# A change to a kernel

A Trainium2 kernel in Tile for eight cores. Each change is traced through the code before it is run; then its result is given, and at the end why.

## The inputs

From the reference program:

~~~python
D_MODEL = 1024
BATCH = 1
SEQ = 512
DEPTH = 2
GRID_W = 64
CTX_LEN = 256
N_MIXERS = 2
N_A = (DEPTH + 1) // 2
N_B = DEPTH // 2
MLA_HEADS = 8
QK_NOPE = 128
QK_ROPE = 64
V_DIM = 128
QK_DIM = QK_NOPE + QK_ROPE
Q_LORA = 384
KV_LORA = 256
ROPE_THETA = 10000.0
Q_BLOCK = 128
GM_CHUNK = 128
GM_GROUPS = 8
GM_HALF = 2 * D_MODEL
GM_GROUP_DIM = GM_HALF // GM_GROUPS
FFN_HIDDEN = 4 * D_MODEL
N_MOD = 6
EPS = 1e-6
kernel_name = "hybrid_mla_gmlp_prefix_dit"
_drawn_inputs = setup_float32
def setup_float32(seed: int = 0) -> dict:
    key = jax.random.key(0)
    ks = jax.random.split(key, 32)
    D = D_MODEL
    def nrm(k, shape, scale):
        return jax.random.normal(k, shape, jnp.float32) * scale
    def gain(k, shape):
        return 1.0 + 0.05 * jax.random.normal(k, shape, jnp.float32)
    return {
        "x": nrm(ks[0], (BATCH, SEQ, D), 1.0),
        "c": nrm(ks[1], (BATCH, D), 1.0),
        "ctx": nrm(ks[2], (BATCH, CTX_LEN, D), 1.0),
        "c_ctx": nrm(ks[3], (D,), 1.0),
        "ada_w": nrm(ks[4], (DEPTH, D, N_MOD * D), 0.5 * D ** -0.5),
        "ada_b": nrm(ks[5], (DEPTH, N_MOD * D), 0.01),
        "norm_mix_g": gain(ks[6], (DEPTH, D)),
        "norm_ffn_g": gain(ks[7], (DEPTH, D)),
        "mla_wq_a": nrm(ks[8], (N_A, D, Q_LORA), D ** -0.5),
        "mla_q_a_norm": gain(ks[9], (N_A, Q_LORA)),
        "mla_wq_b": nrm(ks[10], (N_A, Q_LORA, MLA_HEADS * QK_DIM), Q_LORA ** -0.5),
        "mla_wkv_a": nrm(ks[11], (N_A, D, KV_LORA + QK_ROPE), D ** -0.5),
        "mla_kv_a_norm": gain(ks[12], (N_A, KV_LORA)),
        "mla_wkv_b": nrm(ks[13], (N_A, KV_LORA, MLA_HEADS * (QK_NOPE + V_DIM)), KV_LORA ** -0.5),
        "mla_q_norm": gain(ks[14], (N_A, QK_DIM)),
        "mla_k_norm": gain(ks[15], (N_A, QK_DIM)),
        "mla_wo": nrm(ks[16], (N_A, MLA_HEADS * V_DIM, D), (MLA_HEADS * V_DIM) ** -0.5),
        "gm_w_in": nrm(ks[17], (N_B, D, 2 * GM_HALF), D ** -0.5),
        "gm_ln_g": gain(ks[18], (N_B, GM_HALF)),
        "gm_ln_b": nrm(ks[19], (N_B, GM_HALF), 0.02),
        "gm_ws": nrm(ks[20], (N_B, GM_GROUPS, GM_CHUNK, GM_CHUNK), GM_CHUNK ** -0.5),
        "gm_bs": gain(ks[21], (N_B, GM_GROUPS, GM_CHUNK)),
        "gm_w_out": nrm(ks[22], (N_B, GM_HALF, D), GM_HALF ** -0.5),
        "ffn_w1": nrm(ks[23], (DEPTH, D, FFN_HIDDEN), D ** -0.5),
        "ffn_w2": nrm(ks[24], (DEPTH, FFN_HIDDEN, D), FFN_HIDDEN ** -0.5),
    }
def setup_float32(seed=0):
    import zlib
    import numpy as np
    out = dict(_drawn_inputs(seed))
    spreads = {}
    factors = {'ctx': 5.172,
     'norm_mix_g': 3.273,
     'mla_q_a_norm': 8.0,
     'mla_kv_a_norm': 8.0,
     'mla_q_norm': 8.0,
     'mla_k_norm': 8.0,
     'gm_ln_g': 5.787,
     'gm_ln_b': 25.782,
     'gm_bs': 5.685,
     'norm_ffn_g': 4.388}
    for name, (base, spread) in spreads.items():
        noise = np.random.default_rng([zlib.crc32(name.encode()), seed]).standard_normal(out[name].shape)
        drawn = base * np.exp(spread * noise) if base else spread * noise
        out[name] = __import__('jax').numpy.asarray(drawn.astype(out[name].dtype))
    for name, factor in factors.items():
        out[name] = (out[name] * factor).astype(out[name].dtype)
    return out
def setup_inputs():
    return {k: jnp.asarray(v).astype(jnp.bfloat16) for k, v in setup_float32(0).items()}
~~~

## The kernel

This version passes the check below. Parts that the changes do not touch are left out, as marked.

~~~python
from contextlib import ExitStack
import numpy as np
import concourse.bass as bass
from concourse import mybir
BF = mybir.dt.bfloat16
F16 = mybir.dt.float16
F32 = mybir.dt.float32
I32 = mybir.dt.int32
AF = mybir.ActivationFunctionType
OP = mybir.AluOpType
AX = mybir.AxisListType
EPS = 1e-6
QSC = 1.0 / 16.0
def input_shard_spec():
    a = ("core_a", "core_b", "hbm")
    return {
        "ctx": (None, a, None),
        "c": (None, a),
        "c_ctx": (a,),
        "ada_w": (None, a, None),
        "ffn_w1": (None, None, a),
        "ffn_w2": (None, a, None),
# ... lines 23 to 30 left out
def _rope_table():
    tok = np.arange(512)
    row, col = (tok // 64).astype(np.float32), (tok % 64).astype(np.float32)
    inv = (np.float32(10000.0) ** (-np.arange(0, 32, 2, dtype=np.float32) / 32)).astype(np.float32)
    ar, ac = row[:, None] * inv[None], col[:, None] * inv[None]
    ang = np.concatenate([ar, ar, ac, ac], axis=-1)
    return np.concatenate([np.cos(ang).T, np.sin(ang).T], axis=0).astype(np.float32)
def _const_table():
    import ml_dtypes
    out = np.zeros((128, 384), np.float32)
    out[:, 0:128] = np.eye(128)
    e = np.eye(64)
    out[:, 128:256] = np.block([[e, e], [e, e]])
    p = np.zeros((64, 64))
    for j in range(64):
        p[j ^ 16, j] = 1
    out[0:64, 256:384] = np.concatenate([e, p], axis=1)
    return out.astype(ml_dtypes.bfloat16)
def kernel(tc, ins, outs):
    nc = tc.nc
    V, A, G, PE, SY = nc.vector, nc.scalar, nc.gpsimd, nc.tensor, nc.sync
    rope_d = nc.inline_tensor(_rope_table(), name="rope_tab")
    const_d = nc.inline_tensor(_const_table(), name="const_tab")
    ET = mybir.EngineType
    def dep(inst, on, why):
        tc.add_manual_dep(inst.ins, on.ins.name,
                          mybir.DependencyInfo(mybir.DependencyClass.Sync, mybir.DependencyReason.DATA), reason=why)
    with tc.sbuf_pool(name="wts", bufs=1) as wp, tc.sbuf_pool(name="work", bufs=2) as wk, \
# ... lines 59 to 61 left out
        def T(shape, dt, name):
            return wp.tile(shape, dt, name=name)
        def M(shape, dt, name, bufs=1):
            return mp.tile(shape, dt, name=name, bufs=bufs)
        def W(shape, dt, name):
            return wk.tile(shape, dt, name=name)
        def bank(name="bk"):
            return ps.tile([128, 512], F32, name=name, tag="bank", bufs=4)
        def dbank(name="db"):
            return ps.tile([128, 1024], F32, name=name, tag="dbank", bufs=2)
        m1r = T([128, 8, 32], F32, "m1r")
        m2r = T([128, 8, 32], F32, "m2r")
        m3r = T([128, 8, 48], F32, "m3r")
# ... lines 75 to 78 left out
        hr = [[[T([128, 8, 32, 4], F16, f"hr{i}{s}{h}") for h in range(2)] for s in range(2)] for i in range(2)]
        pr = [[[T([128, 8, 4, 32], BF, f"pr{i}{s}{h}") for h in range(2)] for s in range(2)] for i in range(2)]
# ... lines 81 to 89 left out
        ada1 = M([128, 2048], BF, "ada1")
        ada2 = M([128, 4096], BF, "ada2")
        xs = M([96, 1024], BF, "xs")
        ccol = M([128, 2], BF, "ccol")
        rows = M([37, 128], BF, "rows")
        rows2 = M([2, 192], BF, "rows2")
        brow = M([96, 128], BF, "brow")
# ... lines 97 to 101 left out
        tabo = M([128, 96], F32, "tabo")
        def kp(ap):
            return ap.rearrange("(k p) f -> p k f", p=128)
        def col(ap):
            return ap.rearrange("(p o) -> p o", o=1)
        V.memset(pesr[:], 0.0)
        with tc.collective(replica_groups=[list(range(8))], shared_outs=[t[:] for t in shared], sems=38) as cc, \
                tc.manual_schedule(engines={ET.PE, ET.Pool, ET.DVE, ET.Activation, ET.SP}):
            sem_i = [0]
            def bcast(out, in_, repeat=None, rearrange=None):
                s = cc.sems[sem_i[0]]
                sem_i[0] += 1
                kw = dict(repeat=repeat) if repeat else dict(rearrange=rearrange)
                inc = cc.remote_dma_broadcast_einops(out, in_, remote_sem=s, **kw)
                cc.wait_inc(s, inc, acquire=[out])
            def load(out, in_, gate=None):
                i = SY.dma_start(out=out, in_=in_)
                if gate is not None:
                    dep(i, gate, "load gate")
                return i
            A.dma_start(out=ccol[:, 0:1], in_=col(ins["c"][0]))
            A.dma_start(out=ada1[:, 0:1024], in_=ins["ada_w"][0, :, 0:1024])
            A.dma_start(out=ada1[:, 1024:2048], in_=ins["ada_w"][0, :, 1024:2048])
            A.preload_act_table_set("natural_log_exp_and_others")
            A.dma_start(out=cst[:], in_=const_d[:])
            pid = SY.partition_id()
            SY.dma_start(out=xs[0:32, :], in_=ins["x"][0, bass.ds(pid * 32, 32), :])
            SY.dma_start(out=xs[32:64, :], in_=ins["x"][0, bass.ds(pid * 32 + 256, 32), :])
            SY.dma_start(out=wa[:, 0:4, 384:704], in_=kp(ins["mla_wkv_a"][0])[:, 0:4, :])
            SY.dma_start(out=wa[:, 4:8, 384:704], in_=kp(ins["mla_wkv_a"][0])[:, 4:8, :])
            SY.dma_start(out=tabo[:, 0:32], in_=rope_d[:, bass.ds(pid * 32, 32)])
            SY.dma_start(out=tabo[:, 32:64], in_=rope_d[:, bass.ds(pid * 32 + 256, 32)])
            G.dma_start(out=ccol[:, 1:2], in_=col(ins["c_ctx"][:]))
            G.dma_start(out=xs[64:96, :], in_=ins["ctx"][0])
            G.dma_start(out=brow[:], in_=ins["ada_b"][:].rearrange("l (k p) -> (l k) p", p=128))
            G.dma_start(out=rows[0:16, :], in_=ins["norm_mix_g"][:].rearrange("l (k p) -> (l k) p", p=128))
            G.dma_start(out=rows[32:35, :], in_=ins["mla_q_a_norm"][0].rearrange("(k p) -> k p", p=128))
            G.dma_start(out=rows[35:37, :], in_=ins["mla_kv_a_norm"][0].rearrange("(k p) -> k p", p=128))
            G.dma_start(out=rows2[0:1, :], in_=ins["mla_q_norm"][:])
            G.dma_start(out=rows2[1:2, :], in_=ins["mla_k_norm"][:])
            G.dma_start(out=rows[16:32, :], in_=ins["norm_ffn_g"][:].rearrange("l (k p) -> (l k) p", p=128))
            idb = cst[:, 0:128]
            dupm = cst[:, 128:256]
            perm = cst[0:64, 256:384]
# ... lines 146 to 162 left out
            V.memset(tabo[64:128, 64:96], 0.0)
            def rstd_act(out, ms, scale):
                A.activation(out, ms, AF.Ln, bias=epsc[:], scale=scale)
                A.activation(out, out, AF.Exp, scale=-0.5)
            def warm(pool, n):
                p = pool()
                for _ in range(n):
                    PE.matmul(p[:], lhsT=onb[:], rhs=one5[:], start=True, stop=True)
# ... lines 171 to 176 left out
            V.tensor_tensor(cT[:], cf[:], ccol[:], OP.mult)
            idf = T([128, 128], F16, "idf")
            V.tensor_copy(idf[:], idb)
            pm = bank()
            for j in range(16):
                PE.matmul(pm[:, 2 * j:2 * j + 2], lhsT=ada1[:, 128 * j:128 * j + 128], rhs=cT[:], start=True, stop=True)
            pv = ps.tile([128, 1024], BF, name="pv", tag="bank", bufs=4)
# ... lines 184 to 190 left out
            load(wa[:, 0:4, 0:384], kp(ins["mla_wq_a"][0])[:, 0:4, :], gate=m1w)
            load(wa[:, 4:8, 0:384], kp(ins["mla_wq_a"][0])[:, 4:8, :])
            xj = M([96, 1024], BF, "xj")
            xss = M([96, 2], F32, "xss")
            A.activation(xj[:, 0:512], xs[:, 0:512], AF.Square, accum_out=xss[:, 0:1])
            V.tensor_tensor_reduce(out=xj[:, 512:1024], in0=xs[:, 512:1024], in1=xs[:, 512:1024], scale=1.0, scalar=0.0,
                                   op0=OP.mult, op1=OP.add, accum_out=xss[:, 1:2])
            V.tensor_scalar(xss[:, 1:2], xss[:, 1:2], 1.0 / 1024, EPS, OP.mult, OP.add)
            xrs = M([96, 1], F32, "xrs")
            A.activation(xrs[:], xss[:, 0:1], AF.Ln, bias=xss[:, 1:2], scale=1.0 / 1024)
            A.activation(xrs[:], xrs[:], AF.Exp, scale=-0.5)
            px = ps.tile([128, 8, 96], BF, name="px", tag="bank", bufs=4)
            for k in range(8):
                PE.transpose(px[:, k, :], xs[:, 128 * k:128 * k + 128], idb[0:96, 0:96])
            xT = T([128, 8, 96], BF, "xT")
            V.tensor_copy(xT[:], px[:])
            xdg = M([96, 96], F16, "xdg")
            V.tensor_scalar(xdg[:], idf[0:96, 0:96], xrs[:], None, OP.mult)
            prx = bank()
            PE.matmul(prx[:, 0:96], lhsT=onh1[0:96, :], rhs=xdg[:], start=True, stop=True)
            pv = ps.tile([128, 1024], BF, name="pv", tag="bank", bufs=4)
# ... lines 212 to 216 left out
            xr = M([128, 8, 96], F16, "xr")
            V.tensor_tensor(xr[:], xT[:], prx[:, 0:96].unsqueeze(1).broadcast_to([128, 8, 96]), OP.mult)
            V.tensor_copy(cols[:, 0:37], pv[:, 0:37])
            def rot_cols(eng, t, base, lo, hi):
                src = t[:, lo:hi, base:base + 64].rearrange("p k (g h i) -> p k g h i", g=2, h=2)
                dst = t[:, lo:hi, base + 64:base + 128].rearrange("p k (g h i) -> p k g h i", g=2, h=2)
                eng.tensor_scalar(dst[:, :, :, 0, :], src[:, :, :, 1, :], -1.0, None, OP.mult)
                eng.tensor_copy(dst[:, :, :, 1, :], src[:, :, :, 0, :])
            rot_cols(G, wa, 640, 0, 4)
            rot_cols(G, wa, 640, 4, 8)
            mixg = [cols[:, 8 * l:8 * l + 8] for l in range(2)]
            ffng = [cols[:, 16 + 8 * l:24 + 8 * l] for l in range(2)]
            qan, kvan = cols[:, 32:35], cols[:, 35:37]
            warm(bank, 5)
            m1 = T([128, 16, 3], F16, "m1")
            m1f = T([128, 16, 2], F32, "m1f")
            V.tensor_reduce(out=m1f[:].rearrange("p a b -> p (a b)"), in_=m1r[:].rearrange("p r f -> p f r"),
                            axis=AX.X, op=OP.add)
            g1f = T([128, 8, 2], F32, "g1f")
            V.scalar_tensor_tensor(g1f[:], m1f[:, 8:16, :], 1.0,
                                   mixg[0].unsqueeze(2).broadcast_to([128, 8, 2]), OP.add, OP.mult)
            hT = M([128, 8, 96], F16, "hT")
            for k in range(6, 8):
                A.activation(hT[:, k, 0:64], xr[:, k, 0:64], AF.Identity, bias=m1f[:, k, 0:1], scale=g1f[:, k, 0:1])
                A.activation(hT[:, k, 64:96], xr[:, k, 64:96], AF.Identity, bias=m1f[:, k, 1:2], scale=g1f[:, k, 1:2])
            gb1 = T([128, 2, 8, 2], F16, "gb1")
            V.tensor_copy(gb1[:, 0], g1f[:])
            V.tensor_copy(gb1[:, 1], m1f[:, 0:8, :])
            for lo in (0, 3):
                for i, op in ((0, OP.mult), (1, OP.add)):
                    src = xr if i == 0 else hT
                    V.tensor_tensor(hT[:, lo:lo + 3, 0:64], src[:, lo:lo + 3, 0:64],
                                    gb1[:, i, lo:lo + 3, 0:1].broadcast_to([128, 3, 64]), op)
                    V.tensor_tensor(hT[:, lo:lo + 3, 64:96], src[:, lo:lo + 3, 64:96],
                                    gb1[:, i, lo:lo + 3, 1:2].broadcast_to([128, 3, 32]), op)
            V.tensor_copy(cols[:, 38:40], pv[:, 38:40])
            V.tensor_copy(gcol[:], pv[0:64, 40:42])
            dupf = T([128, 128], F16, "dupf")
            V.tensor_copy(dupf[:], dupm)
            pg = bank()
            PE.matmul(pg[:, 0:2], lhsT=perm, rhs=gcol[:], start=True, stop=True)
            gpe = T([128, 2], F32, "gpe")
            V.tensor_copy(gpe[:], pg[:, 0:2])
            V.tensor_scalar(tabo[:], tabo[:], gpe[:, 1:2], None, OP.mult)
# ... lines 261 to 267 left out
            load(ada2[:, 0:2048], ins["ada_w"][0, :, 2048:4096])
            load(ada2[:, 2048:4096], ins["ada_w"][0, :, 4096:6144])
            pkv = bank()
            ko = (0, 1, 2, 6, 7, 3, 4, 5)
            for k in ko:
                for t in range(3):
                    PE.matmul(pkv[:, 96 * t:96 * t + 96], lhsT=wa[:, k, 384 + 128 * t:512 + 128 * t],
                              rhs=hT[:, k, :], start=(k == 0 and t == 0), stop=(k == 5 and t == 2))
            sqkv = M([128, 192], BF, "sqkv")
            A.activation(sqkv[:], pkv[:, 0:192], AF.Square)
            sqpe = M([64, 96], BF, "sqpe")
# ... lines 279 to 282 left out
            def qproj(t):
                for k in range(8):
                    PE.matmul(pq[:, 64 * t:64 * t + 64], lhsT=wa[:, k, 128 * t:128 * t + 128],
                              rhs=hT[:, k, 0:64], start=(k == 0), stop=(k == 7))
# ... lines 287 to 306 left out
            qproj(2)
            sqq = M([128, 192], BF, "sqq")
            A.activation(sqq[:], pq[:, 0:192], AF.Square)
            pn2 = bank()
            for t in range(3):
                PE.matmul(pn2[:, 0:64], lhsT=onb[:], rhs=sqq[:, 64 * t:64 * t + 64], start=(t == 0), stop=(t == 2))
            rq = M([128, 64], F32, "rq")
# ... lines 314 to 317 left out
                                               OP.mult, OP.mult)
            bcast(qr[:].rearrange("p r a b -> p r (a b)"), qs[:].rearrange("p a b -> p (a b)"),
                  repeat="R p f -> S p R f")
            def modulation(pool, w, nb, recv, lo, name):
                p = pool()
                for j in range(nb):
                    PE.matmul(p[:, j:j + 1], lhsT=w[:, 128 * j:128 * j + 128], rhs=cT[:, 0:1], start=True, stop=True)
                sm = T([128, nb], F32, name + "s")
                V.scalar_tensor_tensor(sm[:], bcol[:, lo:lo + nb], 0.125, p[:, 0:nb], OP.mult, OP.add)
                bcast(recv[:], sm[:], repeat="R p f -> S p R f")
            def modsum(nb, recv, name):
                m = T([128, nb], F32, name)
                V.tensor_reduce(out=m[:], in_=recv[:].rearrange("p r f -> p f r"), axis=AX.X, op=OP.add)
                return m
            modulation(bank, ada2, 32, m2r, 16, "m2")
            for j in range(4):
                load(wo[:, 2 * j:2 * j + 2, :], kp(ins["mla_wo"][0])[:, 2 * j:2 * j + 2, :], gate=qlast if j == 0 else None)
            def ffn_views(t, l):
                w1, w2 = kp(ins["ffn_w1"][l]), kp(ins["ffn_w2"][l])
                tv = t[:, 0:4, :].rearrange("p a b -> p (a b)").rearrange("p (k f) -> p k f", k=8)
                return tv, t[:, 4:8, :], w1, w2
# ... lines 339 to 354 left out
            def ktok(b, g):
                return kvr[:, :, b, 32 * g:32 * g + 32]
# ... lines 357 to 375 left out
            def qmm(pp, c0):
                for s in range(2):
                    for b in range(3):
                        PE.matmul(pp[:, 256 * s:256 * s + 256], lhsT=wqb[:, b, c0:c0 + 128],
                                  rhs=qr[:, :, b, 32 * s:32 * s + 32], start=(b == 0), stop=(b == 2))
# ... lines 381 to 401 left out
            def scores(t):
                S = dbank()
                for g in range(3):
                    PE.matmul(S[:, 256 * g:256 * g + 256], lhsT=qn[:, 128 * t:128 * t + 128],
                              rhs=kn[:, 256 * g:256 * g + 256], start=True, stop=False)
                    PE.matmul(S[:, 256 * g:256 * g + 256], lhsT=qp[:, 128 * t:128 * t + 128], rhs=ktok(2, g),
                              start=False, stop=True)
                Ss[t] = S
            def top(t):
                Sp = mp.tile([128, 768], F32, name="Sp", bufs=2)
                mx = wk.tile([128, 1], F32, name="mx")
                V.tensor_tensor_reduce(out=Sp[:], in0=Ss[t][:, 0:768], in1=rk[:], scale=1.0, scalar=-3.0e38,
                                       op0=OP.mult, op1=OP.max, accum_out=mx[:])
                nmx = wk.tile([128, 1], F32, name="nmx")
                V.tensor_scalar(nmx[:], mx[:], srq[:, t:t + 1], -1.0, OP.mult, OP.mult)
                Sps[t], nms[t] = Sp, nmx
            def expo(t):
                P = mp.tile([128, 768], F16, name="P", bufs=2)
                sm = wk.tile([128, 1], F32, name="sm")
                A.activation(P[:], Sps[t][:], AF.Exp, bias=nms[t][:], scale=srq[:, t:t + 1], accum_out=sm[:])
                Ps[t] = (P, sm)
            def normp(t):
                P, sm = Ps[t]
                V.reciprocal(sm[:], sm[:])
                V.tensor_scalar(P[:], P[:], sm[:], None, OP.mult)
            def flip(t):
                s, u = divmod(t, 2)
                if u == 0:
                    PTs[s] = mp.tile([128, 6, 256], F16, name="PT", bufs=2)
                pp = ps.tile([128, 6, 128], F16, name="pp", tag="bank", bufs=4)
                for b in range(6):
                    PE.transpose(pp[:, b, :], Ps[t][0][:, 128 * b:128 * b + 128], idf[:])
                return pp
            def unflip(t, pp):
                s, u = divmod(t, 2)
                V.tensor_copy(PTs[s][:, 0:3, 128 * u:128 * u + 128], pp[:, 0:3, :])
                A.copy(PTs[s][:, 3:6, 128 * u:128 * u + 128], pp[:, 3:6, :])
            def values(s):
                po = bank()
                for b in range(6):
                    PE.matmul(po[:, 0:256], lhsT=vv[:, b, :], rhs=PTs[s][:, b, :], start=(b == 0), stop=(b == 5))
                i = A.copy(osb[:, 256 * s:256 * s + 256], po[:, 0:256])
                bcast(orr[s][:], osb[:, 256 * s:256 * s + 256].rearrange("p (r t) -> p r t", r=8),
                      rearrange="R p S f -> S p R f")
                return i
# ... lines 447 to 497 left out
            def project(s):
                pw = bank()
                for b in range(8):
                    for h in range(8):
                        PE.matmul(pw[:, 32 * b:32 * b + 32], lhsT=wo[:, h, 128 * b:128 * b + 128], rhs=orr[s][:, h, :],
                                  start=(h == 0), stop=(h == 7))
                x1t = W([128, 8, 32], F32, "x1t")
                V.tensor_tensor(x1t[:], pw[:, 0:256].rearrange("p (a b) -> p a b", a=8),
                                m2[:, 0:8].unsqueeze(2).broadcast_to([128, 8, 32]), OP.mult)
                V.tensor_tensor(x1[s][:], x1t[:], xT[:, :, 32 * s:32 * s + 32], OP.add)
            project(0)
            g1 = values(1)
            load(w20[:, 2:3, :], w2d[:, 2:3, :], gate=g1)
            bk = [bank]
            class Norm:
                def __init__(self, s, x, gain, shift, dst):
                    self.s, self.x, self.gain, self.shift, self.dst = s, x, gain, shift, dst
                    self.sq = W([128, 8, 32], BF, "sq")
                def square(self, h):
                    A.activation(self.sq[:, 4 * h:4 * h + 4, :], self.x[:, 4 * h:4 * h + 4, :], AF.Square)
                def xgain(self):
                    self.xg = W([128, 8, 32], F32, "xg")
                    G.tensor_tensor(self.xg[:], self.x[:], self.gain.unsqueeze(2).broadcast_to([128, 8, 32]), OP.mult)
                def rstd_a(self):
                    pn = bk[0]()
                    for k in range(8):
                        PE.matmul(pn[:, 0:32], lhsT=onb[:], rhs=self.sq[:, k, :], start=(k == 0), stop=(k == 7))
                    r = W([128, 32], F32, "nr")
                    rstd_act(r[:], pn[:, 0:32], 1.0 / 1024)
                    self.r = r[:]
                def rstd_p1(self):
                    self.pn = pn = bk[0]()
                    for k in range(8):
                        PE.matmul(pn[0:32, 0:1], lhsT=self.sq[:, k, :], rhs=onb[:, 0:1], start=(k == 0), stop=(k == 7))
                    ms = W([32, 1], F32, "ms")
                    V.tensor_scalar(ms[:], pn[0:32, 0:1], 1.0 / 1024, EPS, OP.mult, OP.add)
                    rt = W([32, 1], F32, "rt")
                    G.tensor_tensor(rt[:], ms[:], half[0:32, 0:1], OP.pow)
                    self.rt = rt
                def diag(self):
                    self.dg = W([32, 32], F16, "dg")
                    V.tensor_scalar(self.dg[:], idf[0:32, 0:32], self.rt[:], None, OP.mult)
                def rstd_p2(self):
                    PE.matmul(self.pn[:, 64:96], lhsT=onh, rhs=self.dg[:], start=True, stop=True)
                    self.r = self.pn[:, 64:96]
                def send(self, h):
                    o = slice(4 * h, 4 * h + 4)
                    xn = W([128, 4, 32], F32, "xn")
                    V.tensor_tensor(xn[:], self.xg[:, o, :], self.r.unsqueeze(1).broadcast_to([128, 4, 32]), OP.mult)
                    hs = W([128, 32, 4], F16, f"hs{h}")
                    i = V.tensor_tensor(hs[:].rearrange("p t k -> p k t"), xn[:],
                                        self.shift[:, o].unsqueeze(2).broadcast_to([128, 4, 32]), OP.add)
                    bcast(self.dst[h][:].rearrange("p r t k -> p r (t k)"), hs[:].rearrange("p t k -> p (t k)"),
                          repeat="R p f -> S p R f")
                    return i
            def start_norm(n):
                n.square(0)
                n.square(1)
                n.xgain()
            shf0, gff0 = m2[:, 8:16], m2[:, 24:32]
            nA = Norm(0, x1[0], gf[0][:], shf0, hr[0][0])
            start_norm(nA)
            nA.rstd_a()
            nA.send(0)
            g = nA.send(1)
            load(w20[:, 3:4, :], w2d[:, 3:4, :], gate=g)
            project(1)
            modulation(bank, ada3, 48, m3r, 48, "m3")
            nB = Norm(1, x1[1], gf[0][:], shf0, hr[0][1])
            start_norm(nB)
            nB.rstd_a()
# ... lines 569 to 573 left out
            def bank2(name="b2"):
                return pp2.tile([128, 512], F32, name=name, tag="b2", bufs=8)
            bk[0] = bank2
            lp = phase.enter_context(tc.sbuf_pool(name="late", bufs=1, reuse_waits="tile"))
            def L(shape, dt, name, bufs=1):
                return lp.tile(shape, dt, name=name, bufs=bufs)
            win = L([128, 8, 512], BF, "win")
# ... lines 581 to 583 left out
            def hview(h, k):
                return h[k // 4][:, :, :, k % 4].rearrange("p r t -> p (r t)")
            class Out:
                def __init__(self, w, src, nk, gate, dst):
                    self.w, self.src, self.nk, self.gate, self.dst = w, src, nk, gate, dst
                def half(self, h):
                    w, nk = self.w, self.nk
                    part = W([128, 8, 4, 32], BF, f"part{h}")
                    ps_ = [bank2() for _ in range(4)]
                    for k0 in range(0, nk, 2):
                        for bb in range(4):
                            b = 4 * h + bb
                            for k in range(k0, k0 + 2):
                                PE.matmul(ps_[bb][:, 0:256], lhsT=w[:, k, 128 * b:128 * b + 128],
                                          rhs=self.src[:, k, :], start=(k == 0), stop=(k == nk - 1))
                    for bb in range(4):
                        b = 4 * h + bb
                        o = part[:, :, bb, :]
                        i = ps_[bb][:, 0:256].rearrange("p (r t) -> p r t", r=8)
                        if bb % 2 == 0:
                            A.activation(o, i, AF.Copy, scale=self.gate[:, b:b + 1])
                        else:
                            last = V.tensor_scalar(o, i, self.gate[:, b:b + 1], None, OP.mult)
                    bcast(self.dst[h][:].rearrange("p r a b -> p r (a b)"), part[:].rearrange("p r a b -> p r (a b)"),
                          rearrange="R p S f -> S p R f")
                    return last
            def reduce_add(dst, x, recv, h):
                p = bank2()
                for r in range(8):
                    PE.matmul(p[:, 0:128], lhsT=idb, rhs=recv[h][:, r, :, :].rearrange("p a b -> p (a b)"),
                              start=(r == 0), stop=(r == 7))
                V.tensor_tensor(dst[:, 4 * h:4 * h + 4, :].rearrange("p a b -> p (a b)"), p[:, 0:128],
                                x[:, 4 * h:4 * h + 4, :].rearrange("p a b -> p (a b)"), OP.add)
            def ffn_in(w1, h, mid=None):
                hid = W([128, 4, 256], BF, "hid")
                p = [bank2(), bank2()]
                def dst(m):
                    return p[m // 2][:, 256 * (m % 2):256 * (m % 2) + 256]
                def mms(m, kh):
                    for k in range(4 * kh, 4 * kh + 4):
                        PE.matmul(dst(m), lhsT=w1[:, k, 128 * m:128 * m + 128], rhs=hview(h, k),
                                  start=(k == 0 and m % 2 == 0), stop=(k == 7 and m % 2 == 1))
                def evac(m):
                    rl = W([128, 256], F32, "rl")
                    A.activation(rl[:], dst(m), AF.Relu)
                    V.tensor_tensor(hid[:, m, :], rl[:], rl[:], OP.mult)
                for m in range(4):
                    mms(m, 0)
                for m in range(2):
                    mms(m, 1)
                for m in range(2):
                    evac(m)
                if mid is not None:
                    mid()
                for m in range(2, 4):
                    mms(m, 1)
                for m in range(2, 4):
                    evac(m)
                return hid
            x2 = [T([128, 8, 32], F32, f"x2{s}") for s in range(2)]
            x3 = [T([128, 8, 32], F32, f"x3{s}") for s in range(2)]
            def reduce_both(dst, x, recv):
                reduce_add(dst, x, recv, 0)
                reduce_add(dst, x, recv, 1)
            gin = kp(ins["gm_w_in"][0, :, bass.ds(pid * 256, 256)])
            gin2 = kp(ins["gm_w_in"][0, :, bass.ds(pid * 256 + 2048, 256)])
            load(win[:, :, 256:512], gin2, gate=g)
            load(win[:, :, 0:256], gin)
            hidA = ffn_in(w10, hr[0][0])
            outA = Out(w20, hidA, 4, gff0, pr[0][0])
            outA.half(0)
            outA.half(1)
            m3 = modsum(48, m3r, "m3")
            gm = T([128, 8], F32, "gmg")
            V.scalar_tensor_tensor(gm[:], m3[:, 8:16], 1.0, mixg[1], OP.add, OP.mult)
# ... lines 659 to 662 left out
            pws = pp2.tile([128, 1024], BF, name="pws", tag="b2", bufs=8)
# ... lines 664 to 666 left out
            V.memset(bll[:], 0.0)
            V.tensor_copy(bll[0:2, :], lbt[:])
            V.tensor_copy(brr[0:2, :], bst[:])
            prw = bank2()
            PE.matmul(prw[0:1, 0:128], lhsT=onh1[:, 0:1], rhs=wsT[:], start=True, stop=True)
            V.tensor_copy(brr[0:1, :], prw[0:1, 0:128])
            hidB = ffn_in(w10, hr[0][1], lambda: reduce_both(x2[0], x1[0], pr[0][0]))
            nA = Norm(0, x2[0], gm[:], m3[:, 0:8], hr[1][0])
            start_norm(nA)
            nA.rstd_a()
            outB = Out(w20, hidB, 4, gff0, pr[0][1])
            nA.send(0)
            nA.send(1)
# ... lines 680 to 682 left out
            class Gmlp:
                def __init__(self, s):
                    self.s, self.h = s, hr[1][s]
                    self.pu = bank2("pu")
                    self.uu = L([128, 512], BF, "uu", 2)
                def u(self, c):
                    for k in range(8):
                        PE.matmul(self.pu[:, 256 * c:256 * c + 256], lhsT=win[:, k, 128 * c:128 * c + 128],
                                  rhs=hview(self.h, k), start=(k == 0), stop=(k == 7))
                    if c == 1:
                        A.activation(self.uu[:], self.pu[:], AF.Gelu)
                def v(self):
                    pv_ = bank2()
                    self.gv = gv = L([128, 2, 256], F16, "gv", 2)
                    st = W([128, 4], F32, "st")
                    junk = L([128, 256], F16, "junk", 2)
                    for kh in range(2):
                        for n in range(2):
                            for k in range(4 * kh, 4 * kh + 4):
                                PE.matmul(pv_[:, 256 * n:256 * n + 256], lhsT=hview(self.h, k)[:, 128 * n:128 * n + 128],
                                          rhs=win[:, k, 256:512], start=(k == 0 and n == 0), stop=(k == 7 and n == 1))
                    for n in range(2):
                        A.activation(gv[:, n, :], pv_[:, 256 * n:256 * n + 256], AF.Gelu, accum_out=st[:, n:n + 1])
                        self.last = V.tensor_tensor_reduce(out=junk[:], in0=gv[:, n, :], in1=gv[:, n, :], scale=1.0,
                                                           scalar=0.0, op0=OP.mult, op1=OP.add,
                                                           accum_out=st[:, 2 + n:3 + n])
                    bcast(lnr[self.s][:], st[:], repeat="R p f -> S p R f")
                def gain(self):
                    gv = self.gv
                    self.vg = L([128, 2, 256], F16, "vg", 2)
                    for n in range(2):
                        V.tensor_tensor(self.vg[:, n, :], gv[:, n, :], lng[:], OP.mult)
                def bias(self):
                    self.pmx = bank2()
                    for c in range(2):
                        for n in range(2):
                            PE.matmul(self.pmx[:, 256 * c + 128 * n:256 * c + 128 * n + 128],
                                      lhsT=bll[:, 128 * c:128 * c + 128], rhs=brr[:],
                                      start=(c == 0 and n == 0), stop=False)
# ... lines 722 to 740 left out
                def mix(self):
                    for c in range(2):
                        for n in range(2):
                            o = self.pmx[:, 256 * c + 128 * n:256 * c + 128 * n + 128]
                            PE.matmul(o, lhsT=self.vg[:, n, 128 * c:128 * c + 128], rhs=self.ws[:, n, :], start=False,
                                      stop=False)
                            PE.matmul(o, lhsT=self.mu[:, n, 128 * c:128 * c + 128], rhs=self.ws[:, n, :], start=False,
                                      stop=(c == 1 and n == 1))
                    self.pd = L([128, 2, 256], BF, "prod", 2)
                    for c in range(2):
                        V.tensor_tensor(self.pd[:, c, :], self.pmx[:, 256 * c:256 * c + 256],
                                        self.uu[:, 256 * c:256 * c + 256], OP.mult)
            gg = m3[:, 16:24]
            ga, gb = Gmlp(0), Gmlp(1)
            ga.v()
            load(wout[:], kp(ins["gm_w_out"][0]), gate=ga.last)
            for j in range(4):
                load(w11[:, 2 * j:2 * j + 2, :], w1e[:, 2 * j:2 * j + 2, :])
            reduce_both(x2[1], x1[1], pr[0][1])
            nB = Norm(1, x2[1], gm[:], m3[:, 0:8], hr[1][1])
            start_norm(nB)
# ... lines 762 to 767 left out
            nB.rstd_p2()
            nB.send(0)
            nB.send(1)
            warm(bank2, 4)
            ga.mix()
            outA = Out(wout, ga.pd, 2, gg, pr[1][0])
            outA.half(0)
            outA.half(1)
            gb.v()
            for j in range(4):
                load(w21[:, j:j + 1, :], w2e[:, j:j + 1, :], gate=gb.last if j == 0 else None)
            reduce_both(x3[0], x2[0], pr[1][0])
            nA = Norm(0, x3[0], gf[1][:], m3[:, 24:32], hr[0][0])
            start_norm(nA)
# ... lines 782 to 788 left out
            nA.rstd_p2()
            nA.send(0)
            nA.send(1)
            warm(bank2, 4)
            gb.mix()
            outB = Out(wout, gb.pd, 2, gg, pr[1][1])
            outB.half(0)
            outB.half(1)
            gff1 = m3[:, 40:48]
            hidA = ffn_in(w11, hr[0][0], lambda: reduce_both(x3[1], x2[1], pr[1][1]))
            nB = Norm(1, x3[1], gf[1][:], m3[:, 24:32], hr[0][1])
            start_norm(nB)
            outA = Out(w21, hidA, 4, gff1, pr[0][0])
            nB.rstd_a()
            nB.send(0)
# ... lines 804 to 806 left out
            def final(s, h):
# ... lines 808 to 810 left out
                pf = pp2.tile([32, 4, 128], BF, name="pf", tag="b2", bufs=8)
# ... lines 812 to 818 left out
                bcast(outr[s][0:32, :, 512 * h:512 * h + 512], of[:], repeat="R p f -> S p R f")
            def store(s, lo, hi, gate=None):
                i = SY.dma_start(out=outs[0][0, 256 * s:256 * s + 256, lo:hi].rearrange("(r p) f -> p r f", p=32),
                                 in_=outr[s][0:32, :, lo:hi])
                if gate is not None:
                    dep(i, gate, "store gate")
# ... lines 825 to 836 left out
~~~

## The check

Each version is built for the chip and then run in the instruction-level simulator with its race detector on. The run must end, and the outputs must be finite and agree with the reference within bounds. A version can fail by a data race, a semaphore race, a deadlock, NaN or inf, wrong values, a read of memory that it has not written, or a refusal by the build. The simulator fills memory that was never written with NaN and refuses most reads of bytes that still belong to an earlier tile. Tile gives a tile its slot at its first write; tiles of one tag take their slots in the order in which the code first writes them, while other ready work may be reordered; a deadlock over slots is found when the kernel is built.

## Change 1, to the kernel above

~~~diff
--- before.py
+++ after.py
@@ -120,25 +120,25 @@
                     dep(i, gate, "load gate")
                 return i
             A.dma_start(out=ccol[:, 0:1], in_=col(ins["c"][0]))
-            A.dma_start(out=ada1[:, 0:1024], in_=ins["ada_w"][0, :, 0:1024])
             A.dma_start(out=ada1[:, 1024:2048], in_=ins["ada_w"][0, :, 1024:2048])
             A.preload_act_table_set("natural_log_exp_and_others")
             A.dma_start(out=cst[:], in_=const_d[:])
+            A.dma_start(out=brow[:], in_=ins["ada_b"][:].rearrange("l (k p) -> (l k) p", p=128))
+            SY.dma_start(out=ada1[:, 0:1024], in_=ins["ada_w"][0, :, 0:1024])
             pid = SY.partition_id()
-            SY.dma_start(out=xs[0:32, :], in_=ins["x"][0, bass.ds(pid * 32, 32), :])
-            SY.dma_start(out=xs[32:64, :], in_=ins["x"][0, bass.ds(pid * 32 + 256, 32), :])
+            SY.dma_start(out=xs[0:64, :].rearrange("(s r) d -> s r d", s=2),
+                         in_=ins["x"][0].rearrange("(s r) d -> s r d", s=2)[:, bass.ds(pid * 32, 32), :])
             SY.dma_start(out=wa[:, 0:4, 384:704], in_=kp(ins["mla_wkv_a"][0])[:, 0:4, :])
             SY.dma_start(out=wa[:, 4:8, 384:704], in_=kp(ins["mla_wkv_a"][0])[:, 4:8, :])
             SY.dma_start(out=tabo[:, 0:32], in_=rope_d[:, bass.ds(pid * 32, 32)])
             SY.dma_start(out=tabo[:, 32:64], in_=rope_d[:, bass.ds(pid * 32 + 256, 32)])
             G.dma_start(out=ccol[:, 1:2], in_=col(ins["c_ctx"][:]))
             G.dma_start(out=xs[64:96, :], in_=ins["ctx"][0])
-            G.dma_start(out=brow[:], in_=ins["ada_b"][:].rearrange("l (k p) -> (l k) p", p=128))
             G.dma_start(out=rows[0:16, :], in_=ins["norm_mix_g"][:].rearrange("l (k p) -> (l k) p", p=128))
-            G.dma_start(out=rows[32:35, :], in_=ins["mla_q_a_norm"][0].rearrange("(k p) -> k p", p=128))
-            G.dma_start(out=rows[35:37, :], in_=ins["mla_kv_a_norm"][0].rearrange("(k p) -> k p", p=128))
             G.dma_start(out=rows2[0:1, :], in_=ins["mla_q_norm"][:])
             G.dma_start(out=rows2[1:2, :], in_=ins["mla_k_norm"][:])
+            G.dma_start(out=rows[35:37, :], in_=ins["mla_kv_a_norm"][0].rearrange("(k p) -> k p", p=128))
+            G.dma_start(out=rows[32:35, :], in_=ins["mla_q_a_norm"][0].rearrange("(k p) -> k p", p=128))
             G.dma_start(out=rows[16:32, :], in_=ins["norm_ffn_g"][:].rearrange("l (k p) -> (l k) p", p=128))
             idb = cst[:, 0:128]
             dupm = cst[:, 128:256]
@@ -177,6 +177,8 @@
             V.tensor_tensor(cT[:], cf[:], ccol[:], OP.mult)
             idf = T([128, 128], F16, "idf")
             V.tensor_copy(idf[:], idb)
+            dupf = T([128, 128], F16, "dupf")
+            V.tensor_copy(dupf[:], dupm)
             pm = bank()
             for j in range(16):
                 PE.matmul(pm[:, 2 * j:2 * j + 2], lhsT=ada1[:, 128 * j:128 * j + 128], rhs=cT[:], start=True, stop=True)
@@ -191,19 +193,16 @@
             load(wa[:, 0:4, 0:384], kp(ins["mla_wq_a"][0])[:, 0:4, :], gate=m1w)
             load(wa[:, 4:8, 0:384], kp(ins["mla_wq_a"][0])[:, 4:8, :])
             xj = M([96, 1024], BF, "xj")
-            xss = M([96, 2], F32, "xss")
-            A.activation(xj[:, 0:512], xs[:, 0:512], AF.Square, accum_out=xss[:, 0:1])
-            V.tensor_tensor_reduce(out=xj[:, 512:1024], in0=xs[:, 512:1024], in1=xs[:, 512:1024], scale=1.0, scalar=0.0,
-                                   op0=OP.mult, op1=OP.add, accum_out=xss[:, 1:2])
-            V.tensor_scalar(xss[:, 1:2], xss[:, 1:2], 1.0 / 1024, EPS, OP.mult, OP.add)
             xrs = M([96, 1], F32, "xrs")
-            A.activation(xrs[:], xss[:, 0:1], AF.Ln, bias=xss[:, 1:2], scale=1.0 / 1024)
+            A.activation(xj[:], xs[:], AF.Square, accum_out=xrs[:])
+            A.activation(xrs[:], xrs[:], AF.Ln, bias=epsc[0:96, :], scale=1.0 / 1024)
             A.activation(xrs[:], xrs[:], AF.Exp, scale=-0.5)
             px = ps.tile([128, 8, 96], BF, name="px", tag="bank", bufs=4)
             for k in range(8):
                 PE.transpose(px[:, k, :], xs[:, 128 * k:128 * k + 128], idb[0:96, 0:96])
             xT = T([128, 8, 96], BF, "xT")
             V.tensor_copy(xT[:], px[:])
+            warm(bank, 3)
             xdg = M([96, 96], F16, "xdg")
             V.tensor_scalar(xdg[:], idf[0:96, 0:96], xrs[:], None, OP.mult)
             prx = bank()
@@ -217,6 +216,11 @@
             xr = M([128, 8, 96], F16, "xr")
             V.tensor_tensor(xr[:], xT[:], prx[:, 0:96].unsqueeze(1).broadcast_to([128, 8, 96]), OP.mult)
             V.tensor_copy(cols[:, 0:37], pv[:, 0:37])
+            V.tensor_copy(cols[:, 38:40], pv[:, 38:40])
+            V.tensor_copy(gcol[:], pv[0:64, 40:42])
+            warm(bank, 2)
+            pg = bank()
+            PE.matmul(pg[:, 0:2], lhsT=perm, rhs=gcol[:], start=True, stop=True)
             def rot_cols(eng, t, base, lo, hi):
                 src = t[:, lo:hi, base:base + 64].rearrange("p k (g h i) -> p k g h i", g=2, h=2)
                 dst = t[:, lo:hi, base + 64:base + 128].rearrange("p k (g h i) -> p k g h i", g=2, h=2)
@@ -227,7 +231,7 @@
             mixg = [cols[:, 8 * l:8 * l + 8] for l in range(2)]
             ffng = [cols[:, 16 + 8 * l:24 + 8 * l] for l in range(2)]
             qan, kvan = cols[:, 32:35], cols[:, 35:37]
-            warm(bank, 5)
+            warm(bank, 1)
             m1 = T([128, 16, 3], F16, "m1")
             m1f = T([128, 16, 2], F32, "m1f")
             V.tensor_reduce(out=m1f[:].rearrange("p a b -> p (a b)"), in_=m1r[:].rearrange("p r f -> p f r"),
@@ -236,25 +240,19 @@
             V.scalar_tensor_tensor(g1f[:], m1f[:, 8:16, :], 1.0,
                                    mixg[0].unsqueeze(2).broadcast_to([128, 8, 2]), OP.add, OP.mult)
             hT = M([128, 8, 96], F16, "hT")
-            for k in range(6, 8):
+            for k in range(5, 8):
                 A.activation(hT[:, k, 0:64], xr[:, k, 0:64], AF.Identity, bias=m1f[:, k, 0:1], scale=g1f[:, k, 0:1])
                 A.activation(hT[:, k, 64:96], xr[:, k, 64:96], AF.Identity, bias=m1f[:, k, 1:2], scale=g1f[:, k, 1:2])
             gb1 = T([128, 2, 8, 2], F16, "gb1")
             V.tensor_copy(gb1[:, 0], g1f[:])
             V.tensor_copy(gb1[:, 1], m1f[:, 0:8, :])
-            for lo in (0, 3):
+            for lo, n in ((0, 3), (3, 2)):
                 for i, op in ((0, OP.mult), (1, OP.add)):
                     src = xr if i == 0 else hT
-                    V.tensor_tensor(hT[:, lo:lo + 3, 0:64], src[:, lo:lo + 3, 0:64],
-                                    gb1[:, i, lo:lo + 3, 0:1].broadcast_to([128, 3, 64]), op)
-                    V.tensor_tensor(hT[:, lo:lo + 3, 64:96], src[:, lo:lo + 3, 64:96],
-                                    gb1[:, i, lo:lo + 3, 1:2].broadcast_to([128, 3, 32]), op)
-            V.tensor_copy(cols[:, 38:40], pv[:, 38:40])
-            V.tensor_copy(gcol[:], pv[0:64, 40:42])
-            dupf = T([128, 128], F16, "dupf")
-            V.tensor_copy(dupf[:], dupm)
-            pg = bank()
-            PE.matmul(pg[:, 0:2], lhsT=perm, rhs=gcol[:], start=True, stop=True)
+                    V.tensor_tensor(hT[:, lo:lo + n, 0:64], src[:, lo:lo + n, 0:64],
+                                    gb1[:, i, lo:lo + n, 0:1].broadcast_to([128, n, 64]), op)
+                    V.tensor_tensor(hT[:, lo:lo + n, 64:96], src[:, lo:lo + n, 64:96],
+                                    gb1[:, i, lo:lo + n, 1:2].broadcast_to([128, n, 32]), op)
             gpe = T([128, 2], F32, "gpe")
             V.tensor_copy(gpe[:], pg[:, 0:2])
             V.tensor_scalar(tabo[:], tabo[:], gpe[:, 1:2], None, OP.mult)
@@ -268,11 +266,11 @@
             load(ada2[:, 0:2048], ins["ada_w"][0, :, 2048:4096])
             load(ada2[:, 2048:4096], ins["ada_w"][0, :, 4096:6144])
             pkv = bank()
-            ko = (0, 1, 2, 6, 7, 3, 4, 5)
+            ko = (0, 1, 2, 5, 6, 3, 4, 7)
             for k in ko:
                 for t in range(3):
                     PE.matmul(pkv[:, 96 * t:96 * t + 96], lhsT=wa[:, k, 384 + 128 * t:512 + 128 * t],
-                              rhs=hT[:, k, :], start=(k == 0 and t == 0), stop=(k == 5 and t == 2))
+                              rhs=hT[:, k, :], start=(k == 0 and t == 0), stop=(k == 7 and t == 2))
             sqkv = M([128, 192], BF, "sqkv")
             A.activation(sqkv[:], pkv[:, 0:192], AF.Square)
             sqpe = M([64, 96], BF, "sqpe")
@@ -307,6 +305,7 @@
             qproj(2)
             sqq = M([128, 192], BF, "sqq")
             A.activation(sqq[:], pq[:, 0:192], AF.Square)
+            warm(bank, 1)
             pn2 = bank()
             for t in range(3):
                 PE.matmul(pn2[:, 0:64], lhsT=onb[:], rhs=sqq[:, 64 * t:64 * t + 64], start=(t == 0), stop=(t == 2))
@@ -318,18 +317,27 @@
                                                OP.mult, OP.mult)
             bcast(qr[:].rearrange("p r a b -> p r (a b)"), qs[:].rearrange("p a b -> p (a b)"),
                   repeat="R p f -> S p R f")
-            def modulation(pool, w, nb, recv, lo, name):
-                p = pool()
-                for j in range(nb):
-                    PE.matmul(p[:, j:j + 1], lhsT=w[:, 128 * j:128 * j + 128], rhs=cT[:, 0:1], start=True, stop=True)
-                sm = T([128, nb], F32, name + "s")
-                V.scalar_tensor_tensor(sm[:], bcol[:, lo:lo + nb], 0.125, p[:, 0:nb], OP.mult, OP.add)
-                bcast(recv[:], sm[:], repeat="R p f -> S p R f")
+            class Modulation:
+                def __init__(self, w, nb, recv, lo, name):
+                    self.w, self.nb, self.recv, self.lo, self.name = w, nb, recv, lo, name
+                    self.p = bank()
+                def mms(self, lo, hi):
+                    for j in range(lo, hi):
+                        PE.matmul(self.p[:, j:j + 1], lhsT=self.w[:, 128 * j:128 * j + 128], rhs=cT[:, 0:1],
+                                  start=True, stop=True)
+                def send(self):
+                    nb, lo = self.nb, self.lo
+                    sm = T([128, nb], F32, self.name + "s")
+                    V.scalar_tensor_tensor(sm[:], bcol[:, lo:lo + nb], 0.125, self.p[:, 0:nb], OP.mult, OP.add)
+                    bcast(self.recv[:], sm[:], repeat="R p f -> S p R f")
             def modsum(nb, recv, name):
                 m = T([128, nb], F32, name)
                 V.tensor_reduce(out=m[:], in_=recv[:].rearrange("p r f -> p f r"), axis=AX.X, op=OP.add)
                 return m
-            modulation(bank, ada2, 32, m2r, 16, "m2")
+            mod2 = Modulation(ada2, 32, m2r, 16, "m2")
+            mod2.mms(0, 32)
+            mod2.send()
+            warm(bank, 4)
             for j in range(4):
                 load(wo[:, 2 * j:2 * j + 2, :], kp(ins["mla_wo"][0])[:, 2 * j:2 * j + 2, :], gate=qlast if j == 0 else None)
             def ffn_views(t, l):
@@ -508,6 +516,8 @@
             project(0)
             g1 = values(1)
             load(w20[:, 2:3, :], w2d[:, 2:3, :], gate=g1)
+            mod3 = Modulation(ada3, 48, m3r, 48, "m3")
+            mod3.mms(0, 32)
             bk = [bank]
             class Norm:
                 def __init__(self, s, x, gain, shift, dst):
@@ -554,6 +564,11 @@
                 n.square(0)
                 n.square(1)
                 n.xgain()
+            def mids(n, x, recv):
+                def second():
+                    reduce_add(n.x, x, recv, 1)
+                    start_norm(n)
+                return [lambda: reduce_add(n.x, x, recv, 0), second]
             shf0, gff0 = m2[:, 8:16], m2[:, 24:32]
             nA = Norm(0, x1[0], gf[0][:], shf0, hr[0][0])
             start_norm(nA)
@@ -561,8 +576,11 @@
             nA.send(0)
             g = nA.send(1)
             load(w20[:, 3:4, :], w2d[:, 3:4, :], gate=g)
+            warm(bank, 1)
             project(1)
-            modulation(bank, ada3, 48, m3r, 48, "m3")
+            mod3.mms(32, 48)
+            mod3.send()
+            warm(bank, 1)
             nB = Norm(1, x1[1], gf[0][:], shf0, hr[0][1])
             start_norm(nB)
             nB.rstd_a()
@@ -574,6 +592,8 @@
             def bank2(name="b2"):
                 return pp2.tile([128, 512], F32, name=name, tag="b2", bufs=8)
             bk[0] = bank2
+            for _ in range(4):
+                bank2()
             lp = phase.enter_context(tc.sbuf_pool(name="late", bufs=1, reuse_waits="tile"))
             def L(shape, dt, name, bufs=1):
                 return lp.tile(shape, dt, name=name, bufs=bufs)
@@ -627,14 +647,15 @@
                     rl = W([128, 256], F32, "rl")
                     A.activation(rl[:], dst(m), AF.Relu)
                     V.tensor_tensor(hid[:, m, :], rl[:], rl[:], OP.mult)
+                mids = mid or [lambda: None] * 2
                 for m in range(4):
                     mms(m, 0)
-                for m in range(2):
-                    mms(m, 1)
+                mids[0]()
+                mms(0, 1)
+                mids[1]()
+                mms(1, 1)
                 for m in range(2):
                     evac(m)
-                if mid is not None:
-                    mid()
                 for m in range(2, 4):
                     mms(m, 1)
                 for m in range(2, 4):
@@ -649,10 +670,15 @@
             gin2 = kp(ins["gm_w_in"][0, :, bass.ds(pid * 256 + 2048, 256)])
             load(win[:, :, 256:512], gin2, gate=g)
             load(win[:, :, 0:256], gin)
+            load(wout[:], kp(ins["gm_w_out"][0]))
             hidA = ffn_in(w10, hr[0][0])
             outA = Out(w20, hidA, 4, gff0, pr[0][0])
             outA.half(0)
-            outA.half(1)
+            g = outA.half(1)
+            for j in range(4):
+                load(w11[:, 2 * j:2 * j + 2, :], w1e[:, 2 * j:2 * j + 2, :], gate=g if j == 0 else None)
+            for j in range(4):
+                load(w21[:, j:j + 1, :], w2e[:, j:j + 1, :])
             m3 = modsum(48, m3r, "m3")
             gm = T([128, 8], F32, "gmg")
             V.scalar_tensor_tensor(gm[:], m3[:, 8:16], 1.0, mixg[1], OP.add, OP.mult)
@@ -667,13 +693,12 @@
             V.memset(bll[:], 0.0)
             V.tensor_copy(bll[0:2, :], lbt[:])
             V.tensor_copy(brr[0:2, :], bst[:])
+            nA = Norm(0, x2[0], gm[:], m3[:, 0:8], hr[1][0])
+            hidB = ffn_in(w10, hr[0][1], mids(nA, x1[0], pr[0][0]))
+            nA.rstd_a()
             prw = bank2()
             PE.matmul(prw[0:1, 0:128], lhsT=onh1[:, 0:1], rhs=wsT[:], start=True, stop=True)
             V.tensor_copy(brr[0:1, :], prw[0:1, 0:128])
-            hidB = ffn_in(w10, hr[0][1], lambda: reduce_both(x2[0], x1[0], pr[0][0]))
-            nA = Norm(0, x2[0], gm[:], m3[:, 0:8], hr[1][0])
-            start_norm(nA)
-            nA.rstd_a()
             outB = Out(w20, hidB, 4, gff0, pr[0][1])
             nA.send(0)
             nA.send(1)
@@ -753,9 +778,6 @@
             gg = m3[:, 16:24]
             ga, gb = Gmlp(0), Gmlp(1)
             ga.v()
-            load(wout[:], kp(ins["gm_w_out"][0]), gate=ga.last)
-            for j in range(4):
-                load(w11[:, 2 * j:2 * j + 2, :], w1e[:, 2 * j:2 * j + 2, :])
             reduce_both(x2[1], x1[1], pr[0][1])
             nB = Norm(1, x2[1], gm[:], m3[:, 0:8], hr[1][1])
             start_norm(nB)
@@ -768,14 +790,12 @@
             nB.rstd_p2()
             nB.send(0)
             nB.send(1)
-            warm(bank2, 4)
+            warm(bank2, 1)
             ga.mix()
             outA = Out(wout, ga.pd, 2, gg, pr[1][0])
             outA.half(0)
             outA.half(1)
             gb.v()
-            for j in range(4):
-                load(w21[:, j:j + 1, :], w2e[:, j:j + 1, :], gate=gb.last if j == 0 else None)
             reduce_both(x3[0], x2[0], pr[1][0])
             nA = Norm(0, x3[0], gf[1][:], m3[:, 24:32], hr[0][0])
             start_norm(nA)
@@ -789,15 +809,14 @@
             nA.rstd_p2()
             nA.send(0)
             nA.send(1)
-            warm(bank2, 4)
+            warm(bank2, 1)
             gb.mix()
             outB = Out(wout, gb.pd, 2, gg, pr[1][1])
             outB.half(0)
             outB.half(1)
             gff1 = m3[:, 40:48]
-            hidA = ffn_in(w11, hr[0][0], lambda: reduce_both(x3[1], x2[1], pr[1][1]))
             nB = Norm(1, x3[1], gf[1][:], m3[:, 24:32], hr[0][1])
-            start_norm(nB)
+            hidA = ffn_in(w11, hr[0][0], mids(nB, x2[1], pr[1][1]))
             outA = Out(w21, hidA, 4, gff1, pr[0][0])
             nB.rstd_a()
             nB.send(0)
~~~

### Trace

1. Hunks in order.
 - Input DMAs: `ada1[:, 0:1024]` moves to SP and `brow` to Activation. Two `xs` loads become one with `xs[0:64, :].rearrange("(s r) d -> s r d", s=2)`. `rows` loads are reordered.
 - `dupf` moves up. `xss` goes; `xrs` takes the whole accumulation. `warm(bank, 3)` is added.
 - `cols[:, 38:40]`, `gcol` and `pg` move up, with `warm(bank, 2)`; `warm(bank, 5)` becomes 1.
 - `hT` splits: Activation takes k 5..7, DVE 0..4; `ko` and `stop` follow.
 - `warm(bank, 1)` before `pn2`. `Modulation` becomes a class; `mod3` holds one "bank" tile longer.
 - `mids` is added; `ffn_in` takes a list. Four bare `bank2()` calls.
 - Loads of `wout`, `w11`, `w21` move up. `prw` and the Norm constructors move. `warm(bank2, 4)` becomes 1.

2. Moved DMAs. `brow`, `rows` and `ada1` keep their destinations and sources. `SY.dma_start(out=ada1[:, 0:1024]...)` still precedes `PE.matmul(pm..., lhsT=ada1[...])` in code, so Tile's tracked write-to-read dependency carries the wait whatever the queue. DMAs through different issuers are unordered, but no two of these write the same bytes: rows 0-15, 16-31, 32-34 and 35-36 are disjoint.

3. The merged `xs` load. The destination is 2 x 32 x 1024: s steps 32 partitions, r steps one partition. The source `ins["x"][0]` of 512 rows splits into s=2 of 256, then `bass.ds(pid * 32, 32)`: rows pid*32.. and 256+pid*32... Read flat, s=0 fills partitions 0-31 and s=1 fills 32-63, exactly the two old DMAs.
 Question: is r a legal move over partitions? It is a non-leading dim stepping whole partitions on the SBUF side. The Trainium skill (DMA: Bandwidth & Descriptors) says such a pattern builds and runs but mis-addresses on trn2: the partition comes from dim 0 only, and later steps run inside that partition's row. Under that reading only partitions 0 and 32 are written properly, r=31 falls 31*2048 = 63,488 bytes further along the partition, and partitions 1-31 and 33-63 of `xs` stay unwritten, so the transposes would meet NaN. The page exempts a destination walked through a DGE shape register; the printed lines do not show which form is emitted.
 The check, however, runs a simulator. The skill's SBUF page describes the access pattern's own indexing as flat, `partition * row + element`, under which the load is exact. Which reading the simulator uses is shown nowhere in the code. The place stays open, and it is the largest risk.

4. `xrs`. `A.activation(xj[:], xs[:], AF.Square, accum_out=xrs[:])` sums 1024 squares. Then Ln with `bias=epsc[0:96, :]`, scale 1/1024 gives ln(mean + eps), if `epsc` holds EPS as `rstd_act` already uses it; Exp with -0.5 gives the rstd. Before, the sum was split in two halves; the value agrees. `xj` is [96,1024], fully covered. `xss` has no printed reader left.

5. Early `pg`. `gcol` reads `pv[0:64, 40:42]`, after the same `pv` that `cols[:, 0:37]` reads. `cols` 38-39 come from it too. `perm` is a slice of `cst`, already loaded. Suppose slots rotate in write order from `px`: px 0, warm 1, prx 2, pv 3, warm 0, pg 1, warm 2, pkv 3 (lines 212-216 are left out). The second warm waits for `V.tensor_copy(xT[:], px[:])`, issued earlier; warm on 2 waits for the `xr` multiply; pkv on 3 waits for the `gcol` copy. All of these precede the waiting matmul and none needs it. No cycle among the printed tiles. `gpe` still reads `pg` afterwards.

6. `hT` and `pkv`. Activation writes k=5,6,7. DVE: lo=0,n=3 writes 0-2; lo=3,n=2 writes 3-4. Together 0..7 once each. `ko` = 0,1,2,5,6,3,4,7: first trip k=0,t=0 has start, which clears the whole bank's bits; k=0,t=1 and 2 find clear bits and overwrite their columns; later trips add; the last is k=7,t=2 with stop. Sums complete. `gb1` keeps its full eight columns.

7. `warm(bank, 1)` before `pn2`. It needs one slot beside `pq` and any live kv tile. Lines 287-306 are left out, so a full slot count cannot be formed; the warm tile itself has no reader and frees when its matmuls finish.

8. `mod3`. Its bank is written by `mms(0, 32)`, then 32..47 after `project(1)`. Every matmul has start=True, stop=True in its own column; a later start clears bits and not data, so columns 0-31 stay. Tiles between: `nA.rstd_a` 1, warm 1, `project(1)` 1. With four slots, `mod3` plus three fits even in strict rotation; the next warm waits for the read in `send`, already issued. `ada3` reads move earlier; its load is in left-out lines, but the dependency is tracked.
 Semaphores: the bcast order is nA.send(0), nA.send(1), m3, nB, unchanged, so `sem_i` numbering holds.

9. Bare `bank2()` calls write nothing. A slot is given at first write, so they hold none.

10. `ffn_in` with `mids`. Order on PE: mms(0..3, 0), reduce_add half 0, mms(0,1), reduce_add half 1, mms(1,1), evac 0 and 1, mms(2,1), mms(3,1). Bank p[0]: m=0,k=0 starts, m=1 follows on clear bits, and stop comes at m=1,k=7, before its evac. p[1] likewise. `reduce_add` uses its own tile, so its start clears another bank. Live tiles: 2 plus at most 2 of 8.
 `second` then runs `start_norm`: the squares read x2[0] after both halves were written. `nA` is built before `hidB`, with `gm` defined above it. Activation runs the squares before evac; they wait on DVE's add, which waits on PE's reduce, which waits on `pr[0][0]`, sent by `outA` earlier. No wait points back. For `nB` the same holds with `pr[1][1]` from `outB`. The first call has `mid=None` and gets two no-op lambdas; the local `mids` shadows the outer function only inside `ffn_in`.
 Receiver reuse: second writes into `pr[0][0]` still follow all cores' x2 through later exchanges.

11. Moved loads. `wout`, `w11`, `w21` have their tiles in left-out lines 581-583. `g = outA.half(1)` returns `last`, bound in bb=1 and 3, so the gate exists. `win` loads still used the older `g`. The removed gates `ga.last` and `gb.last` ordered traffic; any WAR dependency remains tracked. SP waits on `outA`, which needs nothing behind it on SP.

12. `prw` moves after `rstd_a`; `brr[0:1, :]` is still overwritten after the `bst` copy and before `bias`. Correct.

13. Weighing. Everything except the merged `xs` DMA closes on printed lines, apart from what rests on left-out lines, such as the unseen slots of step 7. The riskiest access is `xs[0:64, :].rearrange(...)`. Flat indexing fills all 64 partitions and the result matches; the chip's dim-0 reading would leave NaN rows and would come first. With the check made in a simulator and the pattern's own indexing flat, a pass is the likelier forecast, with NaN as the chief alternative.

Verdict before the run: it passes the check (chance of passing: 60 in 100).

### Result

The version read memory that it had not written, or went out of bounds.

~~~text
concourse.bass_interp.WorkerFailure: Worker process crashed during simulation: 1 (exit code 1), 2 (exit code 1), 3 (exit code 1), 4 (exit code 1), 5 (exit code 1), 7 (exit code 1), 8 (exit code 1)
Worker 1 raised ValueError: xs_136: access pattern [[32768, 2], [1, 32768]] at element offset 0, with 2-byte elements, spans bytes [0, 65536) of each partition, counted from the tensor's first byte there, but the tensor's bytes there are [0, 2048). On trn2 a run past the end does not wrap into the next partition: it lands on whatever is allocated after the tensor in the same one. Keep the access inside the tensor, or allocate one tensor that covers the whole range
(The other workers' errors are in this exception's `raised`, and on stderr.)
~~~

## Trying a fix

Step 3 found this fault and left it open. The merged load's destination `xs[0:64, :]` lowers to [[32768, 2], [1, 32768]]: s steps 32 rows of 1024 elements, and r with d folds into a run of 32 x 1024. At 2 bytes that spans 65536 bytes against `xs`'s 2048.

~~~diff
--- before.py
+++ after.py
@@ -127,6 +127,6 @@
             SY.dma_start(out=ada1[:, 0:1024], in_=ins["ada_w"][0, :, 0:1024])
             pid = SY.partition_id()
-            SY.dma_start(out=xs[0:64, :].rearrange("(s r) d -> s r d", s=2),
-                         in_=ins["x"][0].rearrange("(s r) d -> s r d", s=2)[:, bass.ds(pid * 32, 32), :])
+            SY.dma_start(out=xs[0:32, :], in_=ins["x"][0, bass.ds(pid * 32, 32), :])
+            SY.dma_start(out=xs[32:64, :], in_=ins["x"][0, bass.ds(pid * 32 + 256, 32), :])
             SY.dma_start(out=wa[:, 0:4, 384:704], in_=kp(ins["mla_wkv_a"][0])[:, 0:4, :])
             SY.dma_start(out=wa[:, 4:8, 384:704], in_=kp(ins["mla_wkv_a"][0])[:, 4:8, :])
~~~

Two loads, each with its partitions in dim 0, write rows 0-31 and 32-63 inside the 2048 bytes of each partition, as the passing version did. The refusal came early, so it may have hidden a later fault. The open places are the bank slots around the added `warm` calls, the reuse of `pr[0][0]` and `hr`, and the loads moved ahead of their old gates. The build already succeeded, which makes a slot deadlock unlikely. Chance of passing: 82 in 100.

The patched version passed the check.

The pass confirms that the merged load was the fault and that no second one lay behind it in this check; the patched version was not run on a chip. The patch cures it: each load again has its partitions in dim 0. It gives up the change's single DMA for rows 0-63 and keeps every other hunk. The run tested those hunks together, so none is proven alone.

## Why change 1 failed

The case rests on the Trainium skill's page on DMA: on the SBUF side the partition comes from dim 0 only, and later dims run inside that partition. The message adds that a run past the tensor's end does not wrap. Before the change each `xs` load had a plain row slice as its destination, with the row as dim 0. The merged destination steps partitions in its later dim r as well. By the same page, data written so lands in unrelated SBUF bytes on trn2, so a chip would very likely be harmed too (not run); its exemption for a shape register is not shown to apply.

The trace in hindsight. Step 3 cited the right rule, then left the place open: "Which reading the simulator uses is shown nowhere in the code." It took the SBUF page's remark about flat indexing as a possible meaning, although that page states that the chip does not read it so. Step 13 then let the flat reading decide. The printed shapes sufficed to refuse the line.

Step 3's "63,488 bytes further" for r=31 is right (31 x 2048). Its expected symptom, NaN at the transposes, was not what came first: the access itself was refused. Step 10's "Receiver reuse: second writes into `pr[0][0]` still follow all cores' x2 through later exchanges" was asserted without a trace, though the patched version keeps those lines and passed.

To carry over. When a change rearranges the SBUF side of a DMA, as a merge of DMAs may, check that only dim 0 of that side steps partitions (a destination walked through a shape register is exempt) and that the later dims fit the tensor's bytes in one partition; otherwise put the split on the DRAM side or keep the DMAs separate.
